# A change to a kernel

A Trainium2 kernel in Tile. Each change is traced through the code before it is run; then its result is given, and at the end why.

## The inputs

From the reference program:

~~~python
D_MODEL = 1024
BATCH = 1
SEQ = 256
DEPTH = 1
CHUNK = 64
Q_BLOCK = 128
ATT_WIDTH = D_MODEL // 2
ATT_HEAD_DIM = 64
ATT_HEADS = ATT_WIDTH // (2 * ATT_HEAD_DIM)
LRU_WIDTH = D_MODEL - ATT_WIDTH
LRU_BLOCKS = 8
LRU_BLOCK_DIM = LRU_WIDTH // LRU_BLOCKS
LRU_C = 8.0
CONV_WIDTH = 4
IN_COLS = 3 * ATT_WIDTH + 2 * LRU_WIDTH
N_EXPERTS = 32
TOP_K = 4
D_EXPERT = D_MODEL
SWIGLU_LIMIT = 7.0
SWIGLU_ALPHA = 1.702
EXPERT_BLOCK = 256
ALPHA = (2.0 * DEPTH) ** 0.25
BETA = (8.0 * DEPTH) ** -0.25
LN_EPS = 1e-5
SUBLN_EPS = 1e-5
kernel_name = "hybrid_diffattn_rglru_moe_deepnorm"
~~~

The reference program's inputs, by name, type and shape:

~~~text
x: float32 [1, 256, 1024]
ln0_g: float32 [1024]
ln0_b: float32 [1024]
w_in: float32 [1, 1024, 2560]
conv_w: float32 [1, 4, 512]
conv_b: float32 [1, 512]
w_rg_a: float32 [1, 8, 64, 64]
b_rg_a: float32 [1, 8, 64]
w_rg_x: float32 [1, 8, 64, 64]
b_rg_x: float32 [1, 8, 64]
lru_lambda: float32 [1, 512]
lam_q1: float32 [1, 64]
lam_k1: float32 [1, 64]
lam_q2: float32 [1, 64]
lam_k2: float32 [1, 64]
subln_g: float32 [1, 128]
w_out: float32 [1, 1024, 1024]
ln1_g: float32 [1, 1024]
ln1_b: float32 [1, 1024]
w_router: float32 [1, 1024, 32]
b_router: float32 [1, 32]
w_gu: float32 [1, 32, 1024, 2048]
b_gu: float32 [1, 32, 2048]
w_down: float32 [1, 32, 1024, 1024]
b_down: float32 [1, 32, 1024]
ln2_g: float32 [1, 1024]
ln2_b: float32 [1, 1024]
~~~

## The kernel

This version passes the check below. Parts that the changes do not touch are left out, as marked.

~~~python
import math
from contextlib import ExitStack
import concourse.bass as bass
import concourse.tile as tile
from concourse import mybir
from concourse._compat import with_exitstack
from concourse.masks import make_identity
F32 = mybir.dt.float32
F32R = mybir.dt.float32r
I32 = mybir.dt.int32
AF = mybir.ActivationFunctionType
OP = mybir.AluOpType
AX = mybir.AxisListType
ENG = mybir.EngineType
P = 128
D = 1024
T = 256
NT = T // P
KT = D // P
H = 4
NE = 32
CAP = 64
NX = 15
ALPHA = 2.0 ** 0.25
EPS = 1e-5
LAM_INIT = 0.8 - 0.6 * math.exp(-0.0)
BIG = 1e30
BIGGEST = 3.4028234663852886e38
NW1 = 6
LATE = 13
NPRE = 4
SLOTS = (0, 0, 0, 0, 2, 1, 0, 4, 0, 5)
NH = 6
NU = 4
FIN = (10, 12)
WARM = 9
SB = 4
LOP = ((0, 2, 3), (1, 3), (1, 3), (0, 1, 3), (0, 1, 2, 3), (0, 2), (1,))
RING = 1024
TKW = dict(schedule_with_timeline_sim=True)
GROUPS = [[e, e + 1] for e in range(0, NE, 2)]
@with_exitstack
def trunk(ctx, tc, x, ln0_g, ln0_b, w_in, conv_w, conv_b, w_rg_a, b_rg_a, w_rg_x, b_rg_x,
# ... lines 44 to 46 left out
    ctx.enter_context(tc.manual_schedule(engines={ENG.PE, ENG.SP}))
    V, A, PE, G, SP = nc.vector, nc.scalar, nc.tensor, nc.gpsimd, nc.sync
    PSUM = bass.MemoryType.PSUM
    keep = ctx.enter_context(tc.tile_pool(name="keep", bufs=1))
    wpool = ctx.enter_context(tc.tile_pool(name="wpool", bufs=NW1, reuse_waits="tile"))
    sb, sa, sr = ExitStack(), ExitStack(), ExitStack()
    pb = sb.enter_context(tc.tile_pool(name="pb", bufs=1, side="right"))
    pr = sr.enter_context(tc.tile_pool(name="pr", bufs=1, side="right"))
    pa = sa.enter_context(tc.tile_pool(name="pa", bufs=1))
    s1p, s2p = ExitStack(), ExitStack()
    psp = s1p.enter_context(tc.tile_pool(name="psp", bufs=4, space=PSUM, side="right"))
    pss = s2p.enter_context(tc.tile_pool(name="pss", bufs=2, space=PSUM))
    wpool2 = []
    def f32(ap):
        return ap.bitcast(F32)
    def ps1(name):
        return psp.tile([P, 512], F32, tag="ps", name=name)
    def ps2(name):
        return pss.tile([P, 2, 512], F32, tag="sc", name=name)
    acc = [keep.tile([P, D], F32, name=f"acc{t}") for t in range(NT)]
    def kunit(t, name, shape=(P, D)):
        return keep.tile(list(shape), F32, tag=f"K{t}", name=name)
    def unit(tag, name, shape=(P, 4, T), dtype=F32):
        return pa.tile(list(shape), dtype, tag=tag, name=name)
    def wtile(name, pool=0):
        return (wpool, *wpool2)[pool].tile([P, 4096], F32, tag=f"w{pool}", name=name)
    def load_in(c, parts=1, between=()):
        src = w_in[0][:, c * 512:(c + 1) * 512].rearrange("(j p) n -> p j n", p=P)
        ws = []
# ... lines 76 to 85 left out
    def load_out(c):
        ws = []
        ww = wtile(f"wout{c}").rearrange("p (h j n) -> p h j n", h=2, j=2)
        for h in range(2):
            w = ww[:, h]
            o = c * 512 + h * 256
            SP.dma_start(w, w_out[0][o:o + 256, :].rearrange("(j p) n -> p j n", p=P))
            ws.append(w)
        return ws
    def in_pair(c, jp):
        return win[c][jp // 2][:, 2 * (jp % 2):2 * (jp % 2) + 2]
    tmps = [pa.tile([P, 2, T], F32, tag="s", bufs=SB, name=f"xn{k2}") for k2 in range(SB)]
# ... lines 98 to 104 left out
    distm = pa.tile([P, 384], F32, name="distm")
    lamt = pa.tile([1, 6, 64], F32, tag="s", bufs=SB, name="lamt")
    lamr, lam2 = lamt[:, 0:4], lamt[:, 4:6]
    rows_d = pa.tile([16, P], F32, tag="rows", name="rows_d")
    rows_c = pa.tile([32, P], F32, tag="rows", name="rows_c")
    rows_1 = keep.tile([16, P], F32, name="rows_1")
    row_s = pa.tile([1, P], F32, name="row_s")
# ... lines 112 to 122 left out
    for dst, src in ((rows_c[0:16, :], conv_w[0].rearrange("w (b c) -> (w b) c", c=P)),
                     (rows_c[16:20, :], conv_b.rearrange("o (b c) -> (o b) c", c=P)),
                     (rows_c[20:24, :], b_rg_a[0].rearrange("(b two) d -> b (two d)", two=2)),
                     (rows_c[24:28, :], b_rg_x[0].rearrange("(b two) d -> b (two d)", two=2)),
                     (rows_c[28:32, :], lru_lambda.rearrange("o (b c) -> (o b) c", c=P))):
# ... lines 128 to 139 left out
    wr = pb.tile([P, KT, NE], F32, name="wr")
    SP.dma_start(wr.rearrange("p (d j) e -> p d (j e)", j=2), w_router[0].rearrange("(d p j) e -> p d (j e)", p=P, j=2))
    br = pb.tile([1, NE], F32, name="br")
    SP.dma_start(br, b_router)
    bgu = pa.tile([P, 2, 512], F32, tag="atto", name="bgu")
    bgs = [keep.tile([P, 512], F32R, name=f"bgu{i}") for i in range(2)]
# ... lines 146 to 150 left out
    nchunk = [0]
    W = {}
    seq = [(e, h) for e in range(NE - 2) for h in range(NH)]
    seq += [(NE - 2 + i // NU, i % NU) for i in range(2 * NU)]
    seq += [(e, h) for e in (NE - 2, NE - 1) for h in range(NU, NH)]
    def load_chunk():
        i = nchunk[0]
        nchunk[0] += 1
        e, h = seq[i]
        w = wtile(f"we{e}_{h}", SLOTS[i % len(SLOTS)])
        if h < NU:
            SP.dma_start(w, w_gu[0, e].rearrange("(d p j) n -> p d (j n)", p=P, j=2)[:, h])
            for j in range(2):
                W[e, 2 * h + j] = w[:, j * 2 * D:(j + 1) * 2 * D]
            return
        for g in range(2):
            s = w_down[0, e].rearrange("(g b p j) n -> p g b (j n)", g=2, p=P, j=2)[:, g, h - NU]
            c = KT + 2 * (h - NU) + g
            W[e, c] = w[:, g * 2 * D:(g + 1) * 2 * D]
            for q in (slice(0, D), slice(D, 2 * D)) if (i, g) == (len(seq) - 1, 1) else (slice(0, 2 * D),):
                SP.dma_start(W[e, c][:, q], s[:, q])
    def w_dn(e, m, j, c0, n):
        return W[e, KT + m % 2 * 2 + m // 2][:, j * D + c0:j * D + c0 + n]
    for _ in range(NPRE):
        load_chunk()
    ident = keep.tile([P, P], F32, name="ident")
    make_identity(nc, ident)
    warm = keep.tile([P, 1], F32, name="warm")
    eps_t = keep.tile([P, 1], F32, name="eps_t")
    V.memset(eps_t, EPS)
    zero_t = keep.tile([P, 1], F32, name="zero_t")
    V.memset(zero_t, 0.0)
    A.activation(warm, eps_t, AF.Sqrt)
    ones = keep.tile([P, P], F32, name="ones")
# ... lines 185 to 189 left out
    before = pb.tile([P, P], F32, name="before")
    G.memset(before, 1.0)
    G.affine_select(out=before, in_=before, pattern=[[1, P]], compare_op=OP.is_gt, fill=0.0,
                    base=0, channel_multiplier=-1)
    iota2 = keep.tile([P, 2, CAP], F32, name="iota2")
    G.iota(iota2, pattern=[[0, 2], [1, CAP]], base=1, channel_multiplier=0,
           allow_small_or_imprecise_dtypes=True)
    sq = {}
    def ln_var(st, name, pool):
        mv = pool.tile([P, 2], F32, tag="mv", bufs=2, name=f"mv_{name}")
        V.bn_aggr(mv, st)
        rs = pool.tile([P, 1], F32, tag="rs", bufs=2, name=f"rs_{name}")
        sq[name] = A.activation(rs, mv[:, 1:2], AF.Sqrt, bias=eps_t, scale=1.0)
        return mv, rs
    def ln_finish(st, name, pool):
        mv, rs = ln_var(st, name, pool)
        V.reciprocal(rs, rs)
        return mv, rs
    def split(hi, src, lo, eng=None, act=True):
        if act:
            A.activation(hi, src, AF.Copy)
        else:
            V.tensor_copy(hi, src)
        return (eng or V).tensor_sub(lo, src, f32(hi))
    def bcast_row(ps, rows, j, start=True, stop=True):
        PE.matmul(ps, ident[:16, j:j + 1].to_broadcast([16, P]), rows, start=start, stop=stop, skip_group_check=True)
    def pairs(ap):
        return ap.rearrange("p (d q j) -> p d j q", q=P, j=2)
    def small_transpose(dst, src, ps, rows):
        PE.matmul(ps[:, :rows], src, ident[:rows, :rows], start=True, stop=True)
        V.tensor_copy(dst, ps[:, :rows])
    def pieces(name):
        return [pr.tile([P, 1024], F32R, tag=tag, bufs=n, name=f"{tag}{name}") for tag, n in (("hi", 4), ("lo", 3))]
    halves = {}
    def f32hi(c, jp):
        halves[c, jp] = [t.rearrange("p (j n) -> p j n", j=2) for t in pieces(f"{c}_{jp}")]
        return halves[c, jp][0]
    def split_lo(c, jp):
        hi, lo = halves[c, jp]
        (G if jp in LOP[c] else V).tensor_sub(lo, in_pair(c, jp), f32(hi))
    def split_in(c):
        last = None
        for jp in range(4):
            hi, lo = [t.rearrange("p (j n) -> p j n", j=2) for t in pieces(f"{c}_{jp}")]
            i = split(hi, in_pair(c, jp), lo, G if jp in LOP[c] else V)
            halves[c, jp] = hi, lo
            if jp not in LOP[c]:
                last = i
        return last
    def split_out(c):
        for j in range(4):
            if (c, j) == (1, 3):
                hi = pr.tile([P, 1024], F32R, tag="hi", bufs=4, name="hio1_3")
                lo = keep.tile([P, D], F32R, tag="K1", name="loo1_3")
            else:
                hi, lo = pieces(f"o{c}_{j}")
            split(hi, wout[c][j // 2][:, j % 2], lo, G if j in LOP[5 + c] else V)
            halves[5 + c, j] = hi, lo
    lps = [ps2(f"lnb{i}") for i in range(2)]
    wps = [lps[1][:, i] for i in range(2)]
    def busy(n, ps=None):
        for i in range(n):
            PE.matmul(wps[0][:, :P] if ps is None else ps, ident, ident, start=True, stop=True)
    busy(WARM)
    gb = pa.tile([P, 2, KT], F32, name="gb")
    hold = pr.tile([P, 1024], F32R, tag="hi", bufs=4, name="hold")
    V.memset(f32(hold[:, 0:1]), 0.0)
    xh = pr.tile([P, KT, T], F32R, tag="xh", name="xh")
    pst = [psp.tile([P, 2, T], F32, tag="ps", name=f"xT{k2}") for k2 in range(4)]
    st0 = [pa.tile([P, 2, 6], F32, tag="st", bufs=2, name=f"st0_{t}") for t in range(NT)]
    def stats(t, h):
        V.bn_stats(st0[t][:, h], xt[t][:, h * 512:(h + 1) * 512])
    def rows_n(t, mv, rs):
        V.tensor_scalar(xt[t], xt[t], mv[:, 0:1], rs, op0=OP.subtract, op1=OP.mult)
        for k in range(KT):
            PE.transpose(pst[k // 2][:, k % 2, t * P:(t + 1) * P], xt[t][:, k * P:(k + 1) * P], ident)
    def lnb_rows(i, ks):
        for k in ks:
            bcast_row(lps[i][:, k // 4, k % 4 * P:(k % 4 + 1) * P], rows_d, i * KT + k, k % 4 == 0)
    def scaled(k2):
        tmp = tmps[k2]
# ... lines 271 to 281 left out
    def rest(k2):
        sl = slice(2 * k2, 2 * k2 + 2)
        return V.tensor_sub(xo[:, sl], tmps[k2], f32(xh[:, sl]))
    with tc.manual_schedule(engines={ENG.DVE, ENG.Activation}):
# ... lines 286 to 316 left out
    def passes(c, jp, j, k, m):
        hi, lo = halves[c, jp]
        ms = slice(m * P, (m + 1) * P)
        return (hi[:, j, ms], xh[:, k]), (hi[:, j, ms], xo[:, k]), (lo[:, j, ms], xh[:, k])
    def proj(c, ps, ks, ms=(0, 1, 2, 3)):
        for k in ks:
            for m in ms:
                for i, (a, b) in enumerate(passes(c, k // 2, k % 2, k, m)):
                    PE.matmul(ps[m // 2][:, m % 2], a, b, start=k == 0 and m % 2 == 0 and i == 0,
                              stop=k == KT - 1 and i == 2, skip_group_check=True)
    def pj(c):
        return [psp.tile([P, 2, T], F32, tag="ps", name=f"pj{c}_{h}") for h in range(2)]
# ... lines 329 to 331 left out
    ps = pj(0)
# ... lines 333 to 336 left out
    ps = pj(1)
# ... lines 338 to 346 left out
    lams = pa.tile([1, 2], F32, name="lams")
    lam1 = pa.tile([1, 1], F32, name="lam1")
    lam = pa.tile([P, 1], F32, name="lam")
    with tc.issue_after(ln_xo.ins):
        V.tensor_mul(lam2, lamr[:, 0::2, :], lamr[:, 1::2, :])
    V.tensor_reduce(lams, lam2, axis=AX.X, op=OP.add)
    A.activation(lams, lams, AF.Exp)
    V.tensor_sub(lam1, lams[:, 0:1], lams[:, 1:2])
    V.tensor_scalar(lam1, lam1, LAM_INIT, None, op0=OP.add)
    ps = ps2("ps_lam")[:, 0]
# ... lines 357 to 363 left out
    def scores(h):
# ... lines 365 to 370 left out
        s = pa.tile([P, 2, 384], F32, tag="s", bufs=SB, name=f"s{h}")
# ... lines 372 to 374 left out
        mx = pa.tile([P, 2, 2], F32, tag="mx", bufs=2, name=f"mx{h}")
        zs = pa.tile([P, 2, 2], F32, tag="zs", bufs=2, name=f"zs{h}")
# ... lines 377 to 395 left out
    pc = pa.tile([P, 8, 4], F32, name="pc")
# ... lines 397 to 409 left out
    csp = pa.tile([P, 4], F32, name="csp")
    e1 = pa.tile([P, 4], F32, name="e1")
    s1 = pa.tile([P, 4], F32, name="s1")
    z1 = pa.tile([P, 4], F32, name="z1")
    h1 = pa.tile([P, 4], F32, name="h1")
    ncsp = pa.tile([P, 4], F32, name="ncsp")
    V.scalar_tensor_tensor(e1, pc[:, 7], -1.0, pc[:, 7], op0=OP.mult, op1=OP.max)
    A.activation(e1, e1, AF.Exp, scale=-1.0)
    G.tensor_scalar(s1, e1, 2.0, None, op0=OP.add)
# ... lines 419 to 426 left out
    G.tensor_scalar(h1, h1, 2.0, None, op0=OP.mult)
    G.tensor_scalar(csp, pc[:, 7], -1.0, 0.0, op0=OP.mult, op1=OP.max)
    G.tensor_add(csp, csp, h1)
    G.tensor_scalar(ncsp, csp, 8.0, None, op0=OP.mult)
# ... lines 431 to 433 left out
    def values(ks):
        for k in ks:
            hi, lo = halves[2, k // 2]
            for t in range(NT):
                ts = slice(t * P, (t + 1) * P)
                for i, (a, b) in enumerate(((xh[:, k, ts], hi[:, k % 2]), (xo[:, k, ts], hi[:, k % 2]),
                                            (xh[:, k, ts], lo[:, k % 2]))):
                    PE.matmul(vps[t], a, b, start=k == 0 and i == 0, stop=k == KT - 1 and i == 2)
    def weights_t(h):
        ps = ps1(f"aT{h}")
        for i in range(3):
            PE.transpose(ps[:, i * P:(i + 1) * P], sm[h][:, 0, i * P:(i + 1) * P], ident)
        A.activation(sm[h][:, 1], ps[:, :384], AF.Copy)
# ... lines 447 to 455 left out
    for which, dst, bi in ((0, r_t, 5), (1, i_t, 6)):
        for h in range(2):
            ps = psp.tile([P, 2, T], F32, tag="ps", name=f"gate{which}_{h}")
# ... lines 459 to 477 left out
    V.scalar_tensor_tensor(th, a2, 1.0, th, op0=OP.add, op1=OP.mult)
# ... lines 479 to 482 left out
    two = keep.tile([P, 64], F32, name="two")
# ... lines 484 to 486 left out
    gsub = pa.tile([P, 1], F32, name="gsub")
    gb1 = keep.tile([P, 2, KT], F32, name="gb1")
    ps = ps1("gb1_ps")
    small_transpose(gsub, row_s, ps, 1)
    V.tensor_scalar(gsub, gsub, 1.0 - LAM_INIT, None, op0=OP.mult)
    ps = ps1("gb1_ps")
# ... lines 493 to 497 left out
    on = unit("U2", "on", (P, NT, H, P))
    ms = pa.tile([P, NT, H], F32, name="ms")
# ... lines 500 to 517 left out
    wrg = pb.tile([P, KT, NE], F32, name="wrg")
    wrb = pb.tile([P, KT, NE], F32, name="wrb")
    wsum = pb.tile([P, 2, NE], F32, name="wsum")
    cwb = pb.tile([P, 2, NE], F32, name="cwb")
# ... lines 522 to 525 left out
    atth = pa.tile([P, 4, T], F32R, tag="atth", name="atth")
    atto = pa.tile([P, 4, T], F32R, tag="atto", name="atto")
# ... lines 528 to 553 left out
    ps = ps2("cw_ps")[:, 0]
# ... lines 555 to 557 left out
    mix = [[ps1(f"mix{t}_{n}") for n in range(2)] for t in range(NT)]
    def out_mm(t, n, h, o, hl, first, last):
        ts, ns = slice(t * P, (t + 1) * P), slice(n * 512, (n + 1) * 512)
        for i, (a, b) in enumerate(((h[:, ts], hl[0][:, ns]), (o[:, ts], hl[0][:, ns]), (h[:, ts], hl[1][:, ns]))):
            PE.matmul(mix[t][n], a, b, start=first and i == 0, stop=last and i == 2)
# ... lines 563 to 566 left out
    def out_rec(t, n, js=range(4)):
        for j in js:
            out_mm(t, n, rech[:, j], reco[:, j], halves[6, j], False, j == 3)
    pgu, begun, picks = [], {}, {}
    sgu, smc = ExitStack(), ExitStack()
    def open_pgu():
        pgu.append(sgu.enter_context(tc.tile_pool(name="pgu", bufs=3, space=PSUM, reuse_waits="tile")))
    def begin_gu(e, bs=range(2), pk=None):
        ps = begun.setdefault(e, {})
        if not ps:
            picks[e] = keep.tile([P, 2, CAP], F32R, tag="pick", bufs=2, name=f"pick{e}")
            src = pk[:, :, None] if pk is not None else two.rearrange("p (g c) -> p g c", g=2)[:, :, e:e + 1]
            A.activation(picks[e], src.to_broadcast([P, 2, CAP]), AF.Copy)
        for b in bs:
            ps[b] = pgu[-1].tile([P, 512], F32, tag="gu", name=f"h{e}_{b}")
            PE.matmul(ps[b], picks[e].rearrange("p g w -> p (g w)"), bgs[b], start=True, stop=False,
                      skip_group_check=True)
    def hint(label, cond):
        tc.mark_branch_hint_location(label, cond, [ENG.PE])
    n1 = [kunit(t, f"n1_{t}") for t in range(NT)]
    rT = pr.tile([P, KT, T], F32, tag="xh", name="rT")
    sel = keep.tile([P, NT, NE], F32, name="sel")
    gate = keep.tile([P, NT, NE], F32, name="gate")
    posm = keep.tile([P, NT, NE], F32, name="posm")
    st1 = [pb.tile([P, 2, 6], F32, tag="st", bufs=2, name=f"st1_{t}") for t in range(NT)]
    def residual(t, n):
        ns = slice(n * 512, (n + 1) * 512)
        V.scalar_tensor_tensor(acc[t][:, ns], acc[t][:, ns], ALPHA, mix[t][n], op0=OP.mult, op1=OP.add)
        V.bn_stats(st1[t][:, n], acc[t][:, ns])
    def rows_t(t, n):
        ps = ps2(f"rT{t}_{n}")[:, 0] if t == 0 else ps1(f"rT{t}_{n}")
        for j in range(4):
            k = n * 4 + j
            PE.transpose(ps[:, j * P:(j + 1) * P], pairs(acc[t])[:, k // 2, k % 2], ident)
        return A.activation(rT[:, n * 4:n * 4 + 4, t * P:(t + 1) * P], ps.rearrange("p (j n) -> p j n", j=4), AF.Copy)
    def logits(t, ps, ks=range(KT)):
        for k in ks:
            PE.matmul(ps, rT[:, k, t * P:(t + 1) * P], wrg[:, k], start=k == 0, stop=k == KT - 1)
    def small(tag, t, n):
        return pb.tile([P, n], F32, tag=tag, bufs=2, name=f"{tag}{t}")
    L, rem = [], []
    def top4(t, ps, mv, rs):
        nm, lb = small("nm", t, 1), small("lb", t, NE)
        m, z = small("m8", t, 8), small("z", t, NE + 4)
        l, r = keep.tile([P, NE + 4], F32, name=f"L{t}"), keep.tile([P, 2], F32, name=f"rem{t}")
# ... lines 612 to 623 left out
    def normal(t, mv, rs, nm=None):
        if nm is None:
            V.tensor_scalar(n1[t], acc[t], mv[:, 0:1], rs, op0=OP.subtract, op1=OP.mult)
        else:
            A.activation(n1[t], acc[t], AF.Identity, bias=nm, scale=rs)
        G.memset(acc[t], 0.0)
# ... lines 630 to 654 left out
    def hot_tile(es, n, tag):
        return keep.tile([P, NT, n], F32, tag=f"S{tag}", name=f"S{es[0]}")
    def hot_rows(S, t, width, pm, eng):
        for i in range(S.shape[-1] // width):
            last = eng.tensor_scalar(S[:, t, i * width:(i + 1) * width], iota2[:, 0, 0:width], pm[:, t, i:i + 1],
                                     None, op0=OP.is_equal)
        return last
    def gather(es, width, pm, eng, tag):
        S = hot_tile(es, len(es) * width, tag)
        for t in range(NT):
            hot_rows(S, t, width, pm, eng)
        return S, [], tag
    def gather_ps(S, ps, k, t, start):
        n = S.shape[-1]
        PE.matmul(ps[:, (k % 4) * n:(k % 4 + 1) * n], pairs(n1[t])[:, k // 2, k % 2], S[:, t],
                  start=start, stop=t == NT - 1, skip_group_check=True)
    def gather_out(S, xg, ps, k):
        n = S.shape[-1]
        o, s = xg[:, k % 4], ps[:, (k % 4) * n:(k % 4 + 1) * n]
        g, b = gb1[:, 0, k:k + 1], gb1[:, 1, k:k + 1]
        if k >= 4:
            V.tensor_scalar(o, s, g, b, op0=OP.mult, op1=OP.add)
        else:
            A.activation(o, s, AF.Identity, bias=b, scale=g)
    def gather_tile(S, tag, half):
        return wk.tile([P, 4, S.shape[-1]], F32, tag=f"xg{tag}", bufs=2 if tag == "o" else 3, name=f"xg{half}")
    def gather_mm(S, xg, tag, half):
        xg.append(gather_tile(S, tag, half))
        ps = mc("xg_ps")
        ks = range(half * 4, half * 4 + 4)
        for k in ks:
            for t in range(NT):
                gather_ps(S, ps, k, t, t == 0)
        for k in ks:
            gather_out(S, xg[half], ps, k)
    pos = [ps1(f"pos{t}")[:, :NE] for t in range(NT)]
    cps = ps1("cnt_ps")
    spx = ExitStack()
    px = spx.enter_context(tc.tile_pool(name="px", bufs=1, space=PSUM, reuse_waits="tile"))
    xps = [px.tile([P, 512], F32, name="xg_ps0")] + [ps1("xg_ps1")] * 3
    S0 = hot_tile(GROUPS[0], 2 * CAP, "g")
    def placed(t):
        V.scalar_tensor_tensor(posm[:, t], pos[t], 1.0, sel[:, t], op0=OP.add, op1=OP.mult)
        return hot_rows(S0, t, CAP, posm, V)
# ... lines 699 to 709 left out
    cnt = keep.tile([P, NE], F32, name="cnt")
# ... lines 711 to 715 left out
    wk = loop.enter_context(tc.tile_pool(name="wk", bufs=2, side="right", reuse_waits="tile"))
# ... lines 717 to 723 left out
    for i in range(5):
        wpool2.append(ctx.enter_context(tc.tile_pool(name=f"wpool{i + 2}", bufs=1, reuse_waits="tile")))
        if i == 2:
            bd = wpool2[2].tile([P, 2 * D], F32, name="bd")
    for _ in range(len(SLOTS) - NPRE):
# ... lines 729 to 733 left out
    pdn = loop.enter_context(tc.tile_pool(name="pdn", bufs=1, space=PSUM, reuse_waits="tile", side="right"))
    pmc = [smc.enter_context(tc.tile_pool(name="pmc", bufs=3, space=PSUM, reuse_waits="tile", side="right"))]
    def mc(name):
        return pmc[-1].tile([P, 512], F32, tag="gu", name=name)
    def gu_mm(e, xg, o, mid=None):
        if e not in begun or len(begun[e]) < 2:
            begin_gu(e, [b for b in range(2) if b not in begun.get(e, {})])
        ps = begun.pop(e)
        order = [(k, b) for k in range(KT - 2) for b in range(2)]
        order += [(k, b) for b in range(2) for k in range(KT - 2, KT)]
        for i, (k, b) in enumerate(order):
            if mid:
                mid(i)
            for g in range(2):
                c0 = g * D + b * 512
                PE.matmul(ps[b][g * CAP:(g + 1) * CAP], xg[k // 4][:, k % 4, o:o + CAP],
                          W[e, k][:, c0:c0 + 512],
                          start=False, stop=k == KT - 1, skip_group_check=True)
        return ps
    def swiglu(e, ps, b, g):
        ns = slice(b * 256, (b + 1) * 256)
        l = wk.tile([P, 256], F32, tag="l", name=f"l{e}")
        s = wk.tile([P, 256], F32, tag="sg", name=f"sg{e}")
        V.tensor_scalar(g[:, ns], ps[b][:, 0::2], 7.0, None, op0=OP.min)
        A.activation(s, g[:, ns], AF.Sigmoid, scale=1.702)
        V.tensor_scalar(l, ps[b][:, 1::2], 7.0, -7.0, op0=OP.min, op1=OP.max)
        V.scalar_tensor_tensor(l, l, 1.0, g[:, ns], op0=OP.add, op1=OP.mult)
        V.tensor_mul(g[:, ns], l, s)
    def act_t(e, g, b, at):
        ps = mc(f"actT_ps{e}")
        gj = g[:, b * 256:(b + 1) * 256].rearrange("p (u j) -> p j u", j=2)
        for j in range(2):
            PE.transpose(ps[:, j * P:(j + 1) * P], gj[:, j], ident)
        A.activation(at, ps[:, :2 * P].rearrange("p (c n) -> p c n", c=2), AF.Copy)
    def gtile(e):
        return wk.tile([P, 512], F32, tag="g", bufs=1, name=f"g{e}")
    def down_mm(e, at, ps, c):
        b, g = c // 2, c % 2
        for j in range(2):
            for n in range(2):
                gs = slice((n + e) % 2 * CAP, (n + e) % 2 * CAP + CAP)
                PE.matmul(ps[n][gs], at[:, 2 * b + j, g * CAP:(g + 1) * CAP], w_dn(e, 2 * g + b, j, n * 512, 512),
                          start=c + j == 0, stop=c + j == 4, skip_group_check=True)
    def dtiles(e):
        return [pdn.tile([P, 512], F32, tag=f"dn{n}", name=f"y{e}_{n}") for n in range(2)]
    def ytile(e, n):
        return wk.tile([P, 512], F32, tag=f"y{n}", bufs=1, name=f"ysb{e}_{n}")
    def gate_rows(e):
        sg = wk.tile([P, NT, 3 * CAP], F32, tag="sgate", bufs=1, name=f"sgate{e}")
        for i in range(3):
            for t in range(NT):
                o = e + i % 2
                G.tensor_scalar(sg[:, t, i * CAP:(i + 1) * CAP], iota2[:, 0], posm[:, t, o:o + 1],
                                gate[:, t, o:o + 1], op0=OP.is_equal, op1=OP.mult)
        return sg
    def gate_t(e, sg):
        ps = mc(f"gt_ps{e}").rearrange("p (n t) -> p n t", n=2)
        for n in range(2):
            for t in range(NT):
                PE.transpose(ps[:, n, t * P:(t + 1) * P], sg[:, t, n * CAP:n * CAP + P], ident)
        gt = wk.tile([P, 2, T], F32, tag="gtT", bufs=1, name=f"gtT{e}")
        A.activation(gt, ps, AF.Copy)
        return gt
    def combine(t, n, y, gt, pp):
        PE.matmul(pp, gt[:, n, t * P:(t + 1) * P], y, start=True, stop=True)
        ns = slice(n * 512, (n + 1) * 512)
        V.tensor_add(acc[t][:, ns], acc[t][:, ns], pp)
    start = keep.tile([P, NE], F32, name="start")
    upto = keep.tile([P, NE], F32, name="upto")
    posx = keep.tile([P, NT, NE], F32, name="posx")
    todo_x = keep.tile([1, NX + 1], I32, name="todo_x")
    def plan():
        xs = wk.tile([P, NE], F32, tag="sg", name="xs")
        V.tensor_scalar(xs, cnt, float(CAP), None, op0=OP.is_gt)
        for j in range(2, T // CAP):
            V.scalar_tensor_tensor(xs, cnt, float(j * CAP), xs, op0=OP.is_gt, op1=OP.add)
        V.tensor_tensor_scan(upto, ones[:, :NE], xs, 0.0, op0=OP.mult, op1=OP.add)
        V.tensor_sub(start, upto, xs)
        for t in range(NT):
            V.scalar_tensor_tensor(posx[:, t], start, float(CAP), posm[:, t], op0=OP.mult, op1=OP.add)
        le = wk.tile([1, NX, NE], F32, tag="l", bufs=2, name="le")
        lst = wk.tile([1, NX + 1], F32, tag="pm", name="lst")
        V.tensor_tensor(le, upto[:1, None, :].to_broadcast([1, NX, NE]),
                        iota2[:1, 0, :NX, None].to_broadcast([1, NX, NE]), op=OP.is_lt)
        V.tensor_copy(lst[:, 0:1], upto[:1, NE - 1:])
        V.tensor_reduce(lst[:, 1:], le, axis=AX.X, op=OP.add)
        V.tensor_scalar(lst[:, 1:], lst[:, 1:], float(NE - 1), None, op0=OP.min)
        V.tensor_copy(todo_x, lst)
    def extra(i):
        key = f"x{i}"
        ex = nc.values_load(todo_x[0:1, i + 1:i + 2], engines=[ENG.SP], min_val=0, max_val=NE - 1)
        for h in range(NH):
            w = wtile(f"w{key}_{h}", SLOTS[nchunk[0] % len(SLOTS)] if i == 0 else 0)
            nchunk[0] += 1
            if h < NU:
                SP.dma_start(w, w_gu[0][bass.ds(ex, 1)].rearrange("o (d p j) n -> p (o d) (j n)", p=P, j=2)[:, h])
                for j in range(2):
                    W[key, 2 * h + j] = w[:, j * 2 * D:(j + 1) * 2 * D]
            else:
                src = w_down[0][bass.ds(ex, 1)].rearrange("o (g b p j) n -> p (o g) b (j n)", g=2, p=P, j=2)
                for g in range(2):
                    c = KT + 2 * (h - NU) + g
                    W[key, c] = w[:, g * 2 * D:(g + 1) * 2 * D]
                    SP.dma_start(W[key, c], src[:, g, h - NU])
        m = wk.tile([P, NE], F32, tag="mx", bufs=1, name=f"m{key}")
        V.tensor_scalar(m, upto, float(i), None, op0=OP.is_gt)
        V.scalar_tensor_tensor(m, start, float(i), m, op0=OP.is_le, op1=OP.mult)
        pm, gm = [wk.tile([P, NT], F32, tag=tag, bufs=1, name=f"{tag}{key}") for tag in ("pmx", "gmx")]
        for dst, src in ((pm, posx), (gm, gate)):
            tmp = wk.tile([P, NT, NE], F32, tag="l", bufs=2, name=f"t{key}")
            V.tensor_mul(tmp, src, m[:, None, :].to_broadcast([P, NT, NE]))
            V.tensor_reduce(dst, tmp, axis=AX.X, op=OP.add)
        V.tensor_scalar(pm, pm, -float((i + 1) * CAP), None, op0=OP.add)
        tmp = wk.tile([P, 2, NE], F32, tag="l", bufs=2, name=f"p{key}")
        pk = wk.tile([P, 2], F32, tag="pkx", bufs=1, name=f"pk{key}")
        V.tensor_mul(tmp, two.rearrange("p (g c) -> p g c", g=2), m[:, None, :].to_broadcast([P, 2, NE]))
        V.tensor_reduce(pk, tmp, axis=AX.X, op=OP.add)
        S = hot_tile([key], 2 * CAP, "g")[:, :, :CAP]
        sg = wk.tile([P, NT, 2 * CAP], F32, tag="sg", bufs=2, name=f"sgate{key}")
        for t in range(NT):
            V.tensor_scalar(S[:, t], iota2[:, 0], pm[:, t:t + 1], None, op0=OP.is_equal)
            V.tensor_scalar(sg[:, t].rearrange("p (n c) -> p n c", n=2), iota2, pm[:, t:t + 1], gm[:, t:t + 1],
                            op0=OP.is_equal, op1=OP.mult)
        xg = []
        for half in range(2):
            xg.append(gather_tile(S, "g", f"{key}_{half}"))
            ps = mc("xg_ps")
            ks = range(half * 4, half * 4 + 4)
            for k in ks:
# ... lines 863 to 866 left out
        ps = mc(f"gt_ps{key}")
        for t in range(NT):
            PE.transpose(ps[:, t * P:(t + 1) * P], sg[:, t], ident)
        gt = wk.tile([P, 2, T], F32, tag="gtT", bufs=1, name=f"gtT{key}")[:, 0]
        A.activation(gt, ps[:, :T], AF.Copy)
        begin_gu(key, pk=pk)
        h = gu_mm(key, xg, 0)
# ... lines 874 to 876 left out
        at = wk.tile([P, 4, P], F32, tag="actT", bufs=1, name=f"actT{key}")
        for b in range(2):
            act_t(key, g, b, at[:, 2 * b:2 * b + 2])
        ps = dtiles(key)[0]
        for c in range(4):
            b, g = c // 2, c % 2
            for j in range(2):
                for n in range(2):
                    PE.matmul(ps[n * CAP:(n + 1) * CAP], at[:, 2 * b + j, g * CAP:(g + 1) * CAP],
                              w_dn(key, 2 * g + b, j, n * 512, 512),
                              start=c + j == 0, stop=c + j == 4, skip_group_check=True)
        y = ytile(key, 0)
        A.activation(y, ps, AF.Copy)
        for t in range(NT):
            for n in range(2):
                ns = slice(n * CAP, (n + 1) * CAP)
                PE.matmul(fps[t][n], gt[ns, t * P:(t + 1) * P], y[ns], start=False, stop=True, skip_group_check=True)
    def extras(n, i=0):
        with tc.If(n > i, preferred_fallthrough_block=True, label=f"extra{i}"):
            extra(i)
            if i < NX - 1:
                extras(n, i + 1)
    where = {e: (i, j) for i, g in enumerate(GROUPS) for j, e in enumerate(g)}
    xgs = {0: (S0, [xg0], "g")}
    def need(i, eng, half):
        if i < len(GROUPS):
            es = GROUPS[i]
            if i not in xgs:
                xgs[i] = gather(es, CAP, posm[:, :, es[0]:es[-1] + 1], eng, "g")
            gather_mm(*xgs[i], half)
    def start_acc(n):
        w = bd
        ns = slice(n * 512, (n + 1) * 512)
        gT = wk.tile([NE + 1, T], F32, tag="l", name=f"gT{n}")
        ps = mc(f"gT{n}")
        for t in range(NT):
            PE.transpose(ps[:NE, t * P:(t + 1) * P], gate[:, t], ident)
        V.memset(gT[NE:NE + 1], ALPHA)
        V.tensor_copy(gT[:NE], ps[:NE, :T])
        pg = mc(f"g1_{n}")
        PE.matmul(pg, ones[:1], w[:1, D + n * 512:D + (n + 1) * 512], start=True, stop=True)
        for t in range(NT):
            tmp = gtile(f"x{n}_{t}")
            ab = mc(f"ab{n}_{t}")
            V.scalar_tensor_tensor(tmp, n1[t][:, ns], ALPHA, pg, op0=OP.mult, op1=OP.mult)
            PE.matmul(ab, gT[:, t * P:(t + 1) * P], w[:NE + 1, ns], start=True, stop=True)
            V.tensor_add(tmp, tmp, ab)
            V.tensor_add(acc[t][:, ns], acc[t][:, ns], tmp)
# ... lines 925 to 931 left out
    def ahead(e, h):
        while nchunk[0] < min(len(seq), NH * e + h + len(SLOTS)):
            load_chunk()
    def first(e, mid=None):
        gi, gj = where[e]
        ps = gu_mm(e, xgs[gi][1], gj * CAP, mid)
        ahead(e, NU)
        g = gtile(e)
        for b in range(2):
            swiglu(e, ps, b, g)
        return g
    def finish(t):
        if pend:
            for n in range(2):
                combine(t, n, pend[0][n], pend[1], mc(f"cb{e}_{n}"))
    pend = None
    for e in range(NE - 1):
        g = first(e, lambda i: e == 0 and i == 6 and need(0, V, 1))
        if e == 1:
            plan()
        finish(e % 2)
# ... lines 953 to 956 left out
        at = wk.tile([P, 4, P], F32, tag="actT", bufs=1, name=f"actT{e}")
# ... lines 958 to 967 left out
        if e < NE - 2:
            for j in range(4):
                down_mm(e, at, ps, j)
            ahead(e, NH)
# ... lines 972 to 977 left out
    pgu.append(loop.enter_context(tc.tile_pool(name="pend", bufs=2, space=PSUM, reuse_waits="tile")))
    pmc.append(pgu[-1])
    pfin = loop.enter_context(tc.tile_pool(name="pfin", bufs=1, space=PSUM, reuse_waits="tile"))
    fps = [[pfin.tile([P, 512], F32, tag=f"fin{t}_{n}", name=f"fin{t}_{n}") for n in range(2)] for t in range(NT)]
    def fin(t, a, b, ns=range(2), start=False, stop=False):
        for n in ns:
            PE.matmul(fps[t][n], a if a is ident else a[:, n, t * P:(t + 1) * P],
                      b[n] if a is not ident else b[:, n * 512:(n + 1) * 512],
                      start=start, stop=stop, skip_group_check=True)
# ... lines 987 to 989 left out
    nx = nc.values_load(todo_x[0:1, 0:1], engines=[ENG.PE, ENG.DVE, ENG.Activation, ENG.SP], min_val=0, max_val=NX)
# ... lines 991 to 994 left out
    gt = gate_t(e, sg)
    at2 = wk.tile([P, 4, P], F32, tag="xgg", bufs=3, name=f"actT{e}")
# ... lines 997 to 1002 left out
    for j in range(4):
        down_mm(e, at2, ps, j)
    of = out.rearrange("b (t p) d -> p (b t) d", p=P)
# ... lines 1006 to 1008 left out
    for t in range(NT):
        fin(t, gt, y, stop=True)
    extras(nx)
    lnw = wtile("lnc", 5)
    lnc = [lnw[:, i * D:(i + 1) * D] for i in range(2)]
    for i, row in enumerate((ln2_g, ln2_b)):
        SP.dma_start(lnc[i], row.to_broadcast([P, D]))
    st2 = [wk.tile([P, 2, 6], F32, tag="st2", name=f"st2_{t}") for t in range(NT)]
    def scaled_rows(t, n):
        ns = slice(n * 512, (n + 1) * 512)
        mv, rs = ln2[t]
        V.scalar_tensor_tensor(acc[t][:, ns], fps[t][n], mv[:, 0:1], lnc[0][:, ns], op0=OP.subtract, op1=OP.mult)
        V.scalar_tensor_tensor(acc[t][:, ns], acc[t][:, ns], rs, lnc[1][:, ns], op0=OP.mult, op1=OP.add)
    with tc.manual_schedule(engines={ENG.DVE, ENG.Activation}):
# ... lines 1023 to 1030 left out
        ns = slice(512, 1024)
        mv, rs = ln2[1]
        nm = wk.tile([P, 1], F32, bufs=1, name="nm")
# ... lines 1034 to 1038 left out
        A.activation(a, fps[1][1], AF.Identity, bias=nm, scale=rs)
# ... lines 1040 to 1045 left out
        ns = slice(n * 512, (n + 1) * 512)
        SP.dma_start(of[:, t, ns], acc[t][:, ns])
    loop.close()
_INS = ['x', 'ln0_g', 'ln0_b', 'w_in', 'conv_w', 'conv_b', 'w_rg_a', 'b_rg_a', 'w_rg_x', 'b_rg_x',
        'lru_lambda', 'lam_q1', 'lam_k1', 'lam_q2', 'lam_k2', 'subln_g', 'w_out', 'ln1_g', 'ln1_b',
        'w_router', 'b_router', 'w_gu', 'b_gu', 'w_down', 'b_down', 'ln2_g', 'ln2_b']
_OUTS = [((1, 256, 1024), 'float32')]
def kernel(**inputs):
# ... lines 1054 to 1060 left out
    for name in _INS:
        a = _np.ascontiguousarray(inputs[name])
        arrays[f"in_{name}_dram"] = a
        args.append(nc.dram_tensor(f"in_{name}_dram", a.shape, _mybir.dt.from_np(a.dtype), kind="ExternalInput").ap())
    for i, (shape, dtype) in enumerate(_OUTS):
        dt = _mybir.dt.from_np(_np.dtype(dtype))
        args.append(nc.dram_tensor(f"out_{i}_dram", shape, dt, kind="ExternalOutput").ap())
# ... lines 1068 to 1072 left out
~~~

## The check

Each version is built for the chip and then run in the instruction-level simulator with its race detector on. The run must end, and the outputs must be finite and agree with the reference within bounds. A version can fail by a data race, a semaphore race, a deadlock, NaN or inf, wrong values, a read of memory that it has not written, or a refusal by the build. The simulator fills memory that was never written with NaN and refuses most reads of bytes that still belong to an earlier tile. Tile gives a tile its slot at its first write; tiles of one tag take their slots in the order in which the code first writes them, while other ready work may be reordered; a deadlock over slots is found when the kernel is built.

## Change 1, to the kernel above

~~~diff
--- before.py
+++ after.py
@@ -20,14 +20,17 @@
 H = 4
 NE = 32
 CAP = 64
+OCAP = 32
 NX = 15
+FIXED = 4
+WIDE = 12
 ALPHA = 2.0 ** 0.25
 EPS = 1e-5
 LAM_INIT = 0.8 - 0.6 * math.exp(-0.0)
 BIG = 1e30
 BIGGEST = 3.4028234663852886e38
 NW1 = 6
-LATE = 13
+LATE = 21
 NPRE = 4
 SLOTS = (0, 0, 0, 0, 2, 1, 0, 4, 0, 5)
 NH = 6
@@ -153,18 +156,32 @@
     seq = [(e, h) for e in range(NE - 2) for h in range(NH)]
     seq += [(NE - 2 + i // NU, i % NU) for i in range(2 * NU)]
     seq += [(e, h) for e in (NE - 2, NE - 1) for h in range(NU, NH)]
+    def by_register(ex):
+        return (w_gu[0][bass.ds(ex, 1)].rearrange("o (d p j) n -> p (o d) (j n)", p=P, j=2),
+                w_down[0][bass.ds(ex, 1)].rearrange("o (g b p j) n -> p (o g) b (j n)", g=2, p=P, j=2))
+    rows = {}
+    def rows_of(e):
+        if e not in rows:
+            if e < FIXED:
+                rows[e] = (w_gu[0, e].rearrange("(d p j) n -> p d (j n)", p=P, j=2),
+                           w_down[0, e].rearrange("(g b p j) n -> p g b (j n)", g=2, p=P, j=2))
+            else:
+                rows[e] = by_register(nc.values_load(who[0][0:1, e:e + 1], engines=[ENG.SP], min_val=0, max_val=NE - 1))
+        return rows[e]
+    who = []
     def load_chunk():
         i = nchunk[0]
         nchunk[0] += 1
         e, h = seq[i]
         w = wtile(f"we{e}_{h}", SLOTS[i % len(SLOTS)])
+        gu, down = rows_of(e)
         if h < NU:
-            SP.dma_start(w, w_gu[0, e].rearrange("(d p j) n -> p d (j n)", p=P, j=2)[:, h])
+            SP.dma_start(w, gu[:, h])
             for j in range(2):
                 W[e, 2 * h + j] = w[:, j * 2 * D:(j + 1) * 2 * D]
             return
         for g in range(2):
-            s = w_down[0, e].rearrange("(g b p j) n -> p g b (j n)", g=2, p=P, j=2)[:, g, h - NU]
+            s = down[:, g, h - NU]
             c = KT + 2 * (h - NU) + g
             W[e, c] = w[:, g * 2 * D:(g + 1) * 2 * D]
             for q in (slice(0, D), slice(D, 2 * D)) if (i, g) == (len(seq) - 1, 1) else (slice(0, 2 * D),):
@@ -571,11 +588,16 @@
     sgu, smc = ExitStack(), ExitStack()
     def open_pgu():
         pgu.append(sgu.enter_context(tc.tile_pool(name="pgu", bufs=3, space=PSUM, reuse_waits="tile")))
+    swapped = {}
+    def at_place(name, e):
+        if e >= FIXED:
+            return swapped[name]
+        return {"pos": posm, "gate": gate, "two": two.rearrange("p (g c) -> p g c", g=2)}[name]
     def begin_gu(e, bs=range(2), pk=None):
         ps = begun.setdefault(e, {})
         if not ps:
             picks[e] = keep.tile([P, 2, CAP], F32R, tag="pick", bufs=2, name=f"pick{e}")
-            src = pk[:, :, None] if pk is not None else two.rearrange("p (g c) -> p g c", g=2)[:, :, e:e + 1]
+            src = pk[:, :, None] if pk is not None else at_place("two", e)[:, :, e:e + 1]
             A.activation(picks[e], src.to_broadcast([P, 2, CAP]), AF.Copy)
         for b in bs:
             ps[b] = pgu[-1].tile([P, 512], F32, tag="gu", name=f"h{e}_{b}")
@@ -783,8 +805,8 @@
         for i in range(3):
             for t in range(NT):
                 o = e + i % 2
-                G.tensor_scalar(sg[:, t, i * CAP:(i + 1) * CAP], iota2[:, 0], posm[:, t, o:o + 1],
-                                gate[:, t, o:o + 1], op0=OP.is_equal, op1=OP.mult)
+                G.tensor_scalar(sg[:, t, i * CAP:(i + 1) * CAP], iota2[:, 0], at_place("pos", e)[:, t, o:o + 1],
+                                at_place("gate", e)[:, t, o:o + 1], op0=OP.is_equal, op1=OP.mult)
         return sg
     def gate_t(e, sg):
         ps = mc(f"gt_ps{e}").rearrange("p (n t) -> p n t", n=2)
@@ -798,19 +820,58 @@
         PE.matmul(pp, gt[:, n, t * P:(t + 1) * P], y, start=True, stop=True)
         ns = slice(n * 512, (n + 1) * 512)
         V.tensor_add(acc[t][:, ns], acc[t][:, ns], pp)
-    start = keep.tile([P, NE], F32, name="start")
-    upto = keep.tile([P, NE], F32, name="upto")
-    posx = keep.tile([P, NT, NE], F32, name="posx")
-    todo_x = keep.tile([1, NX + 1], I32, name="todo_x")
+    star = wk.tile([P, NE], F32, tag="star", bufs=1, name="star")
+    start = wk.tile([P, NE], F32, tag="start", bufs=1, name="start")
+    upto = wk.tile([P, NE], F32, tag="upto", bufs=1, name="upto")
+    posx = wk.tile([P, NT, NE], F32, tag="posx", bufs=1, name="posx")
+    todo_x = wk.tile([1, NX + 1], I32, tag="todo_x", bufs=1, name="todo_x")
     def plan():
+        def tmp(n=1):
+            return wk.tile([P, n, NE], F32, tag="l", bufs=2, name="tmp")
+        m8 = wk.tile([P, 8], F32, tag="mx", bufs=1, name="m8")
+        V.max(m8, cnt[:, FIXED:])
+        V.memset(star[:, :FIXED], 0.0)
+        V.tensor_scalar(star[:, FIXED:], cnt[:, FIXED:], m8[:, 0:1], None, op0=OP.is_equal)
+        t0 = tmp()[:, 0]
+        V.tensor_tensor_scan(t0, ones[:, :NE], star, 0.0, op0=OP.mult, op1=OP.add)
+        V.scalar_tensor_tensor(star, t0, 1.0, star, op0=OP.is_le, op1=OP.mult)
+        it = iota2[:1, 0, :NE]
+        lst = wk.tile([1, NE + 1], F32, tag="pm", name="lst")
+        t0 = tmp()[:1, 0]
+        V.tensor_scalar(t0, it, -1.0, float(WIDE + 1), op0=OP.mult, op1=OP.add)
+        V.tensor_mul(t0, t0, star[:1])
+        V.scalar_tensor_tensor(lst[:, :NE], it, -1.0, t0, op0=OP.add, op1=OP.add)
+        t0 = tmp()[:1, 0]
+        V.tensor_mul(t0, it, star[:1])
+        V.tensor_reduce(lst[:, NE:], t0, axis=AX.X, op=OP.add)
+        V.tensor_scalar(lst[:, WIDE:WIDE + 1], lst[:, NE:], -1.0, None, op0=OP.add)
+        V.tensor_copy(lst[:, NE:], m8[:1, 0:1])
+        who.append(wk.tile([1, NE + 1], I32, tag="who", bufs=1, name="who"))
+        V.tensor_copy(who[0], lst)
+        sw = star[:, None, :].to_broadcast([P, 2, NE])
+        for name in ("pos", "gate", "two"):
+            src = at_place(name, 0)
+            dst = swapped[name] = wk.tile([P, 2, NE], F32, tag=f"{name}_s", bufs=1, name=f"{name}_s")
+            d = tmp(2)
+            V.tensor_sub(d, src[:, :, WIDE:WIDE + 1].to_broadcast([P, 2, NE]), src)
+            V.tensor_mul(d, d, sw)
+            V.tensor_add(dst, src, d)
+            d = tmp(2)
+            V.tensor_mul(d, src, sw)
+            V.tensor_reduce(dst[:, :, WIDE], d, axis=AX.X, op=OP.add)
+    def plan_rest():
         xs = wk.tile([P, NE], F32, tag="sg", name="xs")
-        V.tensor_scalar(xs, cnt, float(CAP), None, op0=OP.is_gt)
+        past = wk.tile([P, NE], F32, tag="l", bufs=2, name="past")
+        V.scalar_tensor_tensor(past, star, -float(OCAP), cnt, op0=OP.mult, op1=OP.add)
+        V.tensor_scalar(xs, past, float(CAP), None, op0=OP.is_gt)
         for j in range(2, T // CAP):
-            V.scalar_tensor_tensor(xs, cnt, float(j * CAP), xs, op0=OP.is_gt, op1=OP.add)
+            V.scalar_tensor_tensor(xs, past, float(j * CAP), xs, op0=OP.is_gt, op1=OP.add)
         V.tensor_tensor_scan(upto, ones[:, :NE], xs, 0.0, op0=OP.mult, op1=OP.add)
         V.tensor_sub(start, upto, xs)
+        V.tensor_scalar(xs, start, float(CAP), -float(CAP), op0=OP.mult, op1=OP.add)
+        V.scalar_tensor_tensor(xs, star, -float(OCAP), xs, op0=OP.mult, op1=OP.add)
         for t in range(NT):
-            V.scalar_tensor_tensor(posx[:, t], start, float(CAP), posm[:, t], op0=OP.mult, op1=OP.add)
+            V.tensor_add(posx[:, t], posm[:, t], xs)
         le = wk.tile([1, NX, NE], F32, tag="l", bufs=2, name="le")
         lst = wk.tile([1, NX + 1], F32, tag="pm", name="lst")
         V.tensor_tensor(le, upto[:1, None, :].to_broadcast([1, NX, NE]),
@@ -821,20 +882,19 @@
         V.tensor_copy(todo_x, lst)
     def extra(i):
         key = f"x{i}"
-        ex = nc.values_load(todo_x[0:1, i + 1:i + 2], engines=[ENG.SP], min_val=0, max_val=NE - 1)
+        gu, down = by_register(nc.values_load(todo_x[0:1, i + 1:i + 2], engines=[ENG.SP], min_val=0, max_val=NE - 1))
         for h in range(NH):
             w = wtile(f"w{key}_{h}", SLOTS[nchunk[0] % len(SLOTS)] if i == 0 else 0)
             nchunk[0] += 1
             if h < NU:
-                SP.dma_start(w, w_gu[0][bass.ds(ex, 1)].rearrange("o (d p j) n -> p (o d) (j n)", p=P, j=2)[:, h])
+                SP.dma_start(w, gu[:, h])
                 for j in range(2):
                     W[key, 2 * h + j] = w[:, j * 2 * D:(j + 1) * 2 * D]
             else:
-                src = w_down[0][bass.ds(ex, 1)].rearrange("o (g b p j) n -> p (o g) b (j n)", g=2, p=P, j=2)
                 for g in range(2):
                     c = KT + 2 * (h - NU) + g
                     W[key, c] = w[:, g * 2 * D:(g + 1) * 2 * D]
-                    SP.dma_start(W[key, c], src[:, g, h - NU])
+                    SP.dma_start(W[key, c], down[:, g, h - NU])
         m = wk.tile([P, NE], F32, tag="mx", bufs=1, name=f"m{key}")
         V.tensor_scalar(m, upto, float(i), None, op0=OP.is_gt)
         V.scalar_tensor_tensor(m, start, float(i), m, op0=OP.is_le, op1=OP.mult)
@@ -843,7 +903,7 @@
             tmp = wk.tile([P, NT, NE], F32, tag="l", bufs=2, name=f"t{key}")
             V.tensor_mul(tmp, src, m[:, None, :].to_broadcast([P, NT, NE]))
             V.tensor_reduce(dst, tmp, axis=AX.X, op=OP.add)
-        V.tensor_scalar(pm, pm, -float((i + 1) * CAP), None, op0=OP.add)
+        V.tensor_scalar(pm, pm, -float(i * CAP), None, op0=OP.add)
         tmp = wk.tile([P, 2, NE], F32, tag="l", bufs=2, name=f"p{key}")
         pk = wk.tile([P, 2], F32, tag="pkx", bufs=1, name=f"pk{key}")
         V.tensor_mul(tmp, two.rearrange("p (g c) -> p g c", g=2), m[:, None, :].to_broadcast([P, 2, NE]))
@@ -877,7 +937,7 @@
         at = wk.tile([P, 4, P], F32, tag="actT", bufs=1, name=f"actT{key}")
         for b in range(2):
             act_t(key, g, b, at[:, 2 * b:2 * b + 2])
-        ps = dtiles(key)[0]
+        ps = mc(f"y{key}")
         for c in range(4):
             b, g = c // 2, c % 2
             for j in range(2):
@@ -891,6 +951,65 @@
             for n in range(2):
                 ns = slice(n * CAP, (n + 1) * CAP)
                 PE.matmul(fps[t][n], gt[ns, t * P:(t + 1) * P], y[ns], start=False, stop=True, skip_group_check=True)
+    wide = {}
+    def at_wide(label, *parts):
+        with tc.If(wide["n"] > CAP, preferred_fallthrough_block=True, label=label):
+            for part in parts:
+                part()
+    def wide_begin():
+        e = WIDE
+        pm = wk.tile([P, NT, 1], F32, tag="pm", name="pmw")
+        V.tensor_scalar(pm, at_place("pos", e)[:, :, e:e + 1], -float(CAP), None, op0=OP.add)
+        xg = gather([e], OCAP, pm, V, "o")
+        for half in range(2):
+            gather_mm(*xg, half)
+        sg = wk.tile([P, NT, P], F32, tag="sg", name="sgatew")
+        for t in range(NT):
+            V.tensor_scalar(sg[:, t, :OCAP], iota2[:, 0, 0:OCAP], pm[:, t, 0:1], at_place("gate", e)[:, t, e:e + 1],
+                            op0=OP.is_equal, op1=OP.mult)
+            V.tensor_copy(sg[:, t, OCAP:].rearrange("p (g c) -> p g c", c=OCAP),
+                          sg[:, t, None, :OCAP].to_broadcast([P, P // OCAP - 1, OCAP]))
+        ps = mc("gtw_ps")
+        for t in range(NT):
+            PE.transpose(ps[:, t * P:(t + 1) * P], sg[:, t], ident)
+        gt = wk.tile([P, T], F32, tag="gto", bufs=1, name="gtTw")
+        A.activation(gt, ps[:, :T], AF.Copy)
+        pick = wk.tile([P, 2, P], F32R, tag="l", name="pickw")
+        V.memset(f32(pick), 0.0)
+        for b in range(2):
+            V.tensor_copy(pick[:, b].rearrange("p (g b c) -> p b g c", g=2, b=2)[:, b], picks[e][:, :, :OCAP])
+        h = mc("hw")
+        for b in range(2):
+            PE.matmul(h, pick[:, b], bgs[b], start=b == 0, stop=False, skip_group_check=True)
+        wide.update(xg=xg[1], gt=gt, h=h)
+    def wide_mm(d):
+        for k in (2 * d, 2 * d + 1):
+            for g in range(P // OCAP):
+                PE.matmul(wide["h"][g * OCAP:(g + 1) * OCAP], wide["xg"][k // 4][:, k % 4], W[WIDE, k][:, g * 512:(g + 1) * 512],
+                          start=False, stop=k == KT - 1, skip_group_check=True)
+    def wide_act():
+        wide["g"] = wk.tile([P, 256], F32, tag="go", bufs=1, name="gw")
+        swiglu("w", [wide["h"]], 0, wide["g"])
+    def wide_down():
+        ng, n = P // OCAP, 256
+        ao = wk.tile([P, 2, P], F32, tag="l", name="actTw")
+        act_t("w", wide["g"], 0, ao)
+        ps = mc("yw_ps")
+        for k in range(KT):
+            for g in range(ng):
+                m, j = k // 2, k % 2
+                PE.matmul(ps[g * OCAP:(g + 1) * OCAP, :n], ao[:, j, m * OCAP:(m + 1) * OCAP],
+                          w_dn(WIDE, m, j, g * n, n), start=k == 0, stop=k == KT - 1, skip_group_check=True)
+        y = wk.tile([P, n], F32, tag="l", name="yw")
+        A.activation(y, ps[:, :n], AF.Copy)
+        for g in range(ng):
+            gs, ns = slice(g * OCAP, (g + 1) * OCAP), slice(g * n, (g + 1) * n)
+            pp = mc(f"cbw{g}").rearrange("p (t n) -> p t n", t=NT)
+            for t in range(NT):
+                PE.matmul(pp[:, t], wide["gt"][gs, t * P:(t + 1) * P], y[gs, :], start=True, stop=True,
+                          skip_group_check=True)
+            for t in range(NT):
+                V.tensor_add(acc[t][:, ns], acc[t][:, ns], pp[:, t])
     def extras(n, i=0):
         with tc.If(n > i, preferred_fallthrough_block=True, label=f"extra{i}"):
             extra(i)
@@ -902,7 +1021,7 @@
         if i < len(GROUPS):
             es = GROUPS[i]
             if i not in xgs:
-                xgs[i] = gather(es, CAP, posm[:, :, es[0]:es[-1] + 1], eng, "g")
+                xgs[i] = gather(es, CAP, at_place("pos", es[0])[:, :, es[0]:es[-1] + 1], eng, "g")
             gather_mm(*xgs[i], half)
     def start_acc(n):
         w = bd
@@ -946,9 +1065,19 @@
                 combine(t, n, pend[0][n], pend[1], mc(f"cb{e}_{n}"))
     pend = None
     for e in range(NE - 1):
-        g = first(e, lambda i: e == 0 and i == 6 and need(0, V, 1))
+        if e == WIDE:
+            at_wide("wide", wide_begin)
+        g = first(e, lambda i: (e == 0 and i == 6 and need(0, V, 1),
+                                e == WIDE and i in (4, 8, 12) and at_wide(f"wide{i}", lambda: wide_mm(i // 4 - 1))))
+        if e == WIDE:
+            at_wide("wide16", lambda: wide_mm(3), wide_act)
         if e == 1:
             plan()
+        if e == FIXED:
+            plan_rest()
+        if e == WIDE - 1:
+            wide["n"] = nc.values_load(who[0][0:1, NE:NE + 1], engines=[ENG.PE, ENG.DVE, ENG.Activation],
+                                       min_val=0, max_val=T)
         finish(e % 2)
         if e % 2 == 0:
             sg = gate_rows(e)
@@ -968,6 +1097,8 @@
         if e < NE - 2:
             for j in range(4):
                 down_mm(e, at, ps, j)
+            if e == WIDE:
+                at_wide("wide_down", wide_down)
             ahead(e, NH)
         if e % 2:
             pend = [ytile(e, n) for n in range(2)], gt
@@ -1000,6 +1131,7 @@
         down_mm(e - 1, at, ps, j)
         if todo:
             todo.pop(0)()
+    extras(nx)
     for j in range(4):
         down_mm(e, at2, ps, j)
     of = out.rearrange("b (t p) d -> p (b t) d", p=P)
@@ -1008,7 +1140,6 @@
     V.tensor_copy(y[1], ps[1])
     for t in range(NT):
         fin(t, gt, y, stop=True)
-    extras(nx)
     lnw = wtile("lnc", 5)
     lnc = [lnw[:, i * D:(i + 1) * D] for i in range(2)]
     for i, row in enumerate((ln2_g, ln2_b)):
~~~

### Trace

1. Hunks in order.
- Constants: `OCAP = 32`, `FIXED = 4`, `WIDE = 12`; `LATE` 13 to 21.
- `rows_of`/`load_chunk`: experts from 4 up are addressed by an SP register read from `who[0]`.
- `at_place`: places from 4 up read `swapped` copies of pos, gate, two; used in `begin_gu`, `gate_rows`, `need`.
- `star`, `start`, `upto`, `posx`, `todo_x` in `wk`, bufs=1; `plan` builds `who` and `swapped`; `plan_rest` builds the overflow list.
- `extra`: offset `i * CAP`; PSUM from `mc` instead of `dtiles`.
- `wide_*`: five `tc.If` blocks plus `wide_down`, new tags `So`, `xgo`, `gto`, `go`; uses `l`, `sg`, `pm`, `mc`.
- Main loop calls; `extras(nx)` moves ahead of `down_mm(e, at2, ps, j)`.

2. Does `who[0]` exist at the first `rows_of(4)`? Below chunk 180, chunk i belongs to expert i // 6, so expert 4 starts at chunk 24. `ahead(e, h)` loads up to 6e + h + 10. At e=1, `ahead(1, 4)` reaches 20, `plan()` follows, `ahead(1, 6)` reaches 22. At e=2, `ahead(2, 4)` reaches 26 and calls `rows_of(4)`, after `plan()`. `swapped` is first needed by `need(2)` (experts 4, 5) and `begin_gu(4)`; those call sites are in left-out lines and would have to be traced during e=0 or before `plan()` to fail, three experts early.

3. Is the swap right? Take the first maximum at expert s=20. `star` is 1 at 20 only, since `t0 <= 1` keeps the first hit. With `it` = j+1, `t0` = (12 - j)·star, so `lst[20]` = 20 + (-8) = 12 and `lst[j]` = j elsewhere. `lst[NE]` = 21, `lst[12]` = 20, then `lst[NE]` = m8. For s=12, `lst[12]` = 12. `dst[20]` = src[12], and the reduce overwrites `dst[12]` with src[20]. `lst[:, :NE]` and `lst[:, NE:]` cover all 33 elements before the copy. Groups are pairs (even, odd), so e and e+1 fall on the same side of `FIXED`. `V.max` reads 28 columns and writes 8.

4. Overflow arithmetic. Old: pm = start·64 + posm - (i+1)·64. New: posx = posm + start·64 - 64 - 32·star, pm = posx - i·64. For non-star experts both are equal. For the star with start=i, posm=97 gives pm=1, and the wide path covers posm 65..96 through `pm = pos - 64` against iota 1..32. With cnt=90, `past`=58 gives no extra; with cnt=100, `past`=68 gives one. An unselected token has posm=0, so pm ≤ -64 and matches nothing. `extra` indexes unswapped `gate`, `two` and weights with unswapped `upto`, which is consistent.

5. Wide gate/up layout. `W[e, k]` columns are g·1024 + b·512, so block q=2g+b is columns q·512, which `wide_mm` writes to partitions 32q..32q+31. `pick[:, b]` viewed as (g, b, c) has column g·64 + b·32 + c, which is block 2g+b, the same rows. The matmul with b=0 and `start=True` writes all 128 partitions of the bank, b=1 adds, with zeros in the other blocks. `mid(i)` fires at i=4, 8, 12 with d=0, 1, 2, and `wide16` gives d=3, so k=0..7 are each taken once. They come before `ahead(12, 6)`; `wide_mm(3)` follows `ahead(12, 4)` in trace order, which loads chunks 82..85. Chunk 75 (k=6,7, slot list index 5, pool 1) is replaced by chunk 85 (index 5, pool 1, a `wpool2` pool with bufs=1).

6. Does chunk 85 then deadlock against `wide_mm(3)`? The DMA of chunk 85 needs the slot released by chunk 75, whose last reader is `wide_mm(3)` inside the `wide16` block, traced later. Tile places the release after all accessors, so the DMA waits for that block. The block holds PE, DVE and ACT work only, and `wide["n"]` is loaded on those three engines, so SP takes no part in it. `If` blocks are scheduled as discrete units, so the basic block before `wide16` contains the chunk-85 DMA, and its slot frees only in the next block. The slot is given at the first write, which is that DMA, in manually ordered SP code. The release it needs lies in a later block, so the scheduler reaches the end of the block with the DMA unplaced.

7. Checking the pool index of step 5. `SLOTS[5]` = 1 and `SLOTS[4]` = 2; 75 % 10 = 5 and 85 % 10 = 5. Pool 1 is `wpool2[0]`, `bufs=1`. `ahead(11, 6)` reached 82, `ahead(12, 4)` runs to min(192, 86), so chunks 82, 83, 84, 85 are traced inside `first(12)` before `swiglu` and before `wide16`. Chunk 84 replaces chunk 74 (k=4,5), whose last reader `wide_mm(2)` at i=12 precedes it. Chunk 85 has no such ordering: `wide_mm(3)` reads `W[WIDE, 6]` and `W[WIDE, 7]` from tile `we12_3` after tile `we14_1` of the same tag and single slot has been first written in trace order. Both cannot be live in one slot, and the block boundary forbids moving the read ahead of the write.

8. PSUM count for `h`. `mc` has bufs=3, and `h` stays live from `wide_begin` to `wide_act`. Between them `gu_mm` draws from `pgu`, not `pmc`, so `h` holds one of three slots without conflict.

9. Wide down. `g` column u of block q is hidden unit 256q+u; `act_t` gives `ao[:, j]` with partition p = unit 2p+j and column 32q+c. `w_dn(m)` picks chunk g=m//2, b=m%2, rows 256m+2p+j, which matches. Each output block is its own quadrant, so four `start` flags do not clear each other. In the combine, both t matmuls share one row tile and one bank, each a single start/stop; different g use different tiles. Operands starting at partition 96 are new; the Trainium skill (TensorE: Matmul & The Clock Gate) lists tile positions 0/32/64/96.

10. Moved `extras`. `ps` from `dtiles` is live across the block, and `mc(f"y{key}")` avoids that tag; the `pend` pool has two slots, and each `mc` tile is evacuated before the second next. `extra(0)` loads chunks 192..197, indices 2..7, pools 0, 0, 2, 1, 0, 4. The last chunks 190, 191 are pool 0 with six slots, and three more pool-0 loads at i=0 fit; nested trips recycle pool 0 around two held slots. `fps` needs its `start` in left-out lines 987 to 989.

11. Left out: the use of `LATE`, parts of `extra`, the loop body and `kernel`; the SBUF total cannot be formed, and the growth of about 5 KiB is not summed.

12. Weighing. The arithmetic and layouts close. The open fault is step 7: a single-slot weight tile is read inside `wide16` after its successor's DMA was traced in an earlier block. This is present on every build regardless of data, since slots are assigned statically, and it should appear as a slot deadlock while building. A space refusal is possible but cannot be shown. The forecast is a deadlock over the pool-1 slot.

Verdict before the run: it deadlocks (chance of passing: 17 in 100).

### Result

The version deadlocked.

~~~text
DeadlockException: Deadlock detected!
Tile wx0_0_5965 (needed by I-5954, BassTileConditionalBlock from kernel.py::1014) is waiting for a slot of tag 'w0' of pool 'wpool' (bufs=6); only 2 of that tag's slots are held (by we31_4_5789, we31_5_5792), but this control-flow block can't start until as many are free as its body uses.
If the tiles on a line above must be live at the same time, raise bufs= for their tag or give some of them another tag.
  line 1199, in kernel: with _tile.TileContext(nc, **TKW) as tc:
~~~

## Trying a fix

The message says the conditional block from line 1014 needs `wx0_0`, while `we31_4` and `we31_5` hold two of the six `w0` slots. `extra(0)` starts at chunk 192, so its pools are 0, 0, 2, 1, 0, 4: three slots. Nested `extra(1)` puts all six chunks in pool 0, but four are free. The holders' readers, `down_mm(e, at2, ps, j)`, follow the block because the change moved `extras(nx)` ahead of them, so neither can be released first. Step 10 missed this. The same move leaves `gt`, of tag `gtT` with `bufs=1`, live until `fin(t, gt, y, stop=True)`, although `extra` writes another `gtT` tile. The repair must end both lifetimes before the block. A place just after `down_mm` would free only the weights; after `fin` both are free.

~~~diff
--- before.py
+++ after.py
@@ -1132,5 +1132,4 @@
         if todo:
             todo.pop(0)()
-    extras(nx)
     for j in range(4):
         down_mm(e, at2, ps, j)
@@ -1141,4 +1140,5 @@
     for t in range(NT):
         fin(t, gt, y, stop=True)
+    extras(nx)
     lnw = wtile("lnc", 5)
     lnc = [lnw[:, i * D:(i + 1) * D] for i in range(2)]
~~~

After the last `fin`, the readers of `we31_4`, `we31_5` and `gt` precede the block, so all six `w0` slots and the `gtT` slot can be free. The swap, wide path and overflow arithmetic stay. `mc(f"y{key}")` remains safe in the two-slot pool, because the gate/up and transpose tiles are read before it. The patch adds no space. The main risk is a hidden fault in the register-addressed loads, wide blocks or left-out lines. Chance of passing: 77 in 100.

The patched version passed the check.

The pass confirms that returning `extras(nx)` behind the last `fin` removes the deadlock; the patched version was not run on a chip. The patch cures the fault and gives up the early place of the block. "would free only the weights" is false: `at2`, tag `xgg`, is last read there too. "The repair must end both lifetimes before the block" is too strong: the message also offers more `bufs` or other tags. No run tested the `gtT` conflict alone. The forecast on `mc` rests partly on left-out lines.

## Why change 1 failed

The rule is the message's own, for a body that itself first writes all its tiles of the tag, as here: a control-flow block cannot start until as many slots of a tag are free as its body uses. That nested blocks count follows from the numbers: `extra(0)` alone takes three slots of `w0` and four were free, so the refusal rests on the six of `extra(1)`. Before the change `extras(nx)` followed the last `down_mm` and the last `fin`, so no weight chunk of the main loop was still to be read, and `else 0` could take the whole of pool 0.

On a chip. The build stops while the instructions are being ordered, so no program exists and nothing reaches a chip.

On a chip. The build stops while the instructions are being ordered, so no program exists and nothing reaches a chip.

The trace in hindsight. Right outcome, wrong cause. Steps 6, 7 and 12 blamed chunk 85 against `wide_mm(3)` in pool 1. The counts hold (chunks 75 and 85, index 5). Step 6's "reaches the end of the block with the DMA unplaced", step 7's "the block boundary forbids moving the read ahead of the write" and step 12's "present on every build" were guesses about the scheduler, and the deadlock drawn from them does not occur: the patched version keeps those lines and builds. What protects them is not printed.

Step 10 reached the real place and closed it falsely: "nested trips recycle pool 0 around two held slots". It also overlooked `gt` (tag `gtT`, `bufs=1`) and `at2` (tag `xgg`), which in the failing version are read after the block while `extra` draws on the same tags.

Steps 2 and 10 rested partly on left-out lines. On step 11's SBUF doubt: the patched version adds no tag, keeps the new ones and builds, so the space suffices.

To carry over. When a `tc.If` block stands ahead of the last readers of pool tiles, count per tag the slots held across the block against the slots its whole body uses, nested blocks included. Here the block had to find them free at entry.
